# A change to a kernel

A Trainium2 kernel in Tile. Each change is traced through the code before it is run; then its result is given, and at the end why.

## The inputs

From the reference program:

~~~python
D_MODEL = 2048
BATCH = 1
SEQ = 512
DEPTH = 2
D_MIX = D_MODEL
CONV_W = D_MIX // 4
CONV_K = 3
SB_HEADS = 8
SB_HD = 128
SB_W = SB_HEADS * SB_HD
SB_BLOCK = 128
GLA_HEADS = 4
GLA_W = D_MIX - CONV_W - SB_W
GLA_DV = GLA_W // GLA_HEADS
GLA_DK = GLA_DV // 2
GLA_LR = 16
GLA_TAU = 16.0
GLA_CHUNK = 64
EPS = 1e-6
IN_SPLITS = (CONV_W,) * 4 + (SB_W,) * 4 + (GLA_HEADS * GLA_DK,) * 2 + (GLA_W,) * 2 + (GLA_LR,)
N_IN = sum(IN_SPLITS)
kernel_name = "hybrid_conv_stickbreak_gla_parallel"
_drawn_inputs = setup_inputs
def setup_inputs(seed: int = 0) -> dict:
    key = jax.random.key(seed)
    ks = jax.random.split(key, 12)
    f32 = jnp.float32
    n = lambda k, shape: jax.random.normal(k, shape, f32)
    x = n(ks[0], (BATCH, SEQ, D_MODEL))
    norm_g = 1.0 + 0.02 * n(ks[1], (DEPTH, D_MODEL))
    w_in = n(ks[2], (DEPTH, D_MODEL, N_IN)) * D_MODEL ** -0.5
    conv_w = n(ks[3], (DEPTH, CONV_K, CONV_W)) * CONV_K ** -0.5
    conv_b = 0.02 * n(ks[4], (DEPTH, CONV_W))
    sb_qn_g = 1.0 + 0.02 * n(ks[5], (DEPTH, SB_HD))
    sb_kn_g = 1.0 + 0.02 * n(ks[6], (DEPTH, SB_HD))
    gla_w_up = n(ks[7], (DEPTH, GLA_LR, GLA_HEADS * GLA_DK)) * GLA_LR ** -0.5
    gla_b_up = 0.02 * n(ks[8], (DEPTH, GLA_HEADS * GLA_DK))
    gla_on_g = 1.0 + 0.02 * n(ks[9], (DEPTH, GLA_DV))
    w_out = n(ks[10], (DEPTH, D_MIX, D_MODEL)) * (D_MIX ** -0.5) * 0.5
    return {"x": x, "norm_g": norm_g, "w_in": w_in, "conv_w": conv_w, "conv_b": conv_b,
            "sb_qn_g": sb_qn_g, "sb_kn_g": sb_kn_g, "gla_w_up": gla_w_up, "gla_b_up": gla_b_up,
            "gla_on_g": gla_on_g, "w_out": w_out}
def setup_inputs(seed=0):
    import zlib
    import numpy as np
    out = dict(_drawn_inputs(seed))
    spreads = {}
    factors = {'norm_g': 4.135,
     'conv_b': 26.472,
     'sb_qn_g': 35.278,
     'sb_kn_g': 35.661,
     'gla_b_up': 63.602,
     'gla_on_g': 64.0}
    for name, (base, spread) in spreads.items():
        noise = np.random.default_rng([zlib.crc32(name.encode()), seed]).standard_normal(out[name].shape)
        drawn = base * np.exp(spread * noise) if base else spread * noise
        out[name] = __import__('jax').numpy.asarray(drawn.astype(out[name].dtype))
    for name, factor in factors.items():
        out[name] = (out[name] * factor).astype(out[name].dtype)
    return out
~~~

## The kernel

This version passes the check below. Parts that the changes do not touch are left out, as marked.

~~~python
import concourse.bass as bass
import concourse.tile as tile
from concourse import bass_isa, mybir
from concourse._compat import with_exitstack
F32 = mybir.dt.float32
F16 = mybir.dt.float16
BF16 = mybir.dt.bfloat16
I32 = mybir.dt.int32
U8 = mybir.dt.uint8
AF = mybir.ActivationFunctionType
ALU = mybir.AluOpType
AX = mybir.AxisListType
LNEXP = "natural_log_exp_and_others"
PSUM = bass.MemoryType.PSUM
DRAM = bass.MemoryType.DRAM
P = 128
EPS = 1e-6
TAU = 16.0
XBITS = 7.0
RED = bass_isa.ReduceOp
MAGIC = 12582912.0
CV_H, CV_B, CV_C, CV_G = 0, 512, 1024, 1536
SB_Q, SB_K, SB_V, SB_G = 2048, 3072, 4096, 5120
GL_Q, GL_K, GL_V, GL_G, GL_LR = 6144, 6400, 6656, 7168, 7680
CHUNKS = ((((3, 0), (2, 512)), (3, 2)), (((0, 0), (1, 128)), (0, 1)))
SEVEN = {"gla": (), "conv0": (1,), "sb": (1,2), "conv1": (0,), "out": (2, 3, 4, 5, 6)}
@with_exitstack
def hybrid_trunk(ctx, tc, x, norm_g, w_in, conv_w, conv_b, sb_qn_g, sb_kn_g,
                 gla_w_up, gla_b_up, gla_on_g, w_out, out):
    nc = tc.nc
    V, S, G, T = nc.vector, nc.scalar, nc.gpsimd, nc.tensor
    depth, D = norm_g.shape
    seq = x.shape[1]
    KT = D // P
    NT = seq // P
    HK = KT // 2
    GW = 256
    LR = 16
    GX = GW + LR
    QK4 = HK // 2
    WT = QK4 * GX
    NG = D // GW
    const = ctx.enter_context(tc.tile_pool(name="const", bufs=1))
    stage = ctx.enter_context(tc.tile_pool(name="stage", bufs=4))
    wpool = ctx.enter_context(tc.tile_pool(name="wpool", bufs=6))
    big = ctx.enter_context(tc.tile_pool(name="big", bufs=2))
    work = ctx.enter_context(tc.tile_pool(name="work", bufs=2))
    small = ctx.enter_context(tc.tile_pool(name="small", bufs=2))
    psp = ctx.enter_context(tc.tile_pool(name="psp", bufs=3, space=PSUM))
    psz = ctx.enter_context(tc.tile_pool(name="psz", bufs=2, space=PSUM))
    psm = ctx.enter_context(tc.tile_pool(name="psm", bufs=1, space=PSUM))
    dram = ctx.enter_context(tc.tile_pool(name="dram", bufs=1, space=DRAM))
    uid = [0]
    def nm(s):
        uid[0] += 1
        return f"{s}_{uid[0]}"
    def sm(n, tag, bufs=None):
        return small.tile([P, n], F32, tag=tag, name=nm(tag), bufs=bufs)
    def wk(shape, tag, bufs=None, dt=F32):
        return work.tile(shape, dt, tag=tag, name=nm(tag), bufs=bufs)
    def newbig(tag, shape, dt):
        return big.tile(shape, dt, tag="big", name=nm(tag))
    def bank(pool, tag):
        return pool.tile([P, 512], F32, tag=tag, name=nm("ps" + tag))
    def bank2():
        return psz.tile([P, 2, 512], F32, tag="z", name=nm("psz"))
    S.preload_act_table_set(LNEXP)
    xin = x.rearrange("b s d -> (b s) d")
    xs = dram.tile([seq, D], F32, tag="xs", name="xs")
    mixd = dram.tile([KT, P, seq], F32, tag="mixd", name="mixd")
    xt = [newbig("x", [P, 2, D], F32) for _ in range(2)]
    def xload(t):
        nc.sync.dma_start(xt[t // 2][:, t % 2, :], xin[t * P:(t + 1) * P, :])
    grow = wk([4, D // 4], "e")
    nc.sync.dma_start(grow, norm_g[0].rearrange("(r c) -> r c", r=4))
    ngr = const.tile([P, depth, KT], F32, tag="ngr", name="ngr")
    S.dma_start(ngr, norm_g.rearrange("l (p k) -> p l k", k=KT))
    xload(0)
    order = tc.manual_schedule(engines={mybir.EngineType.DVE, mybir.EngineType.Activation})
    order.__enter__()
    ones = const.tile([P, 1], F32, tag="ones", name="ones")
    V.memset(ones, 1.0)
    epst = const.tile([P, 1], F32, tag="epst", name="epst")
    V.memset(epst, EPS)
    colno = wk([P, P], "th", 2)
    V.tensor_tensor_scan(colno, ones.to_broadcast([P, P]), ones.to_broadcast([P, P]), -1.0, ALU.mult, ALU.add)
    parno = wk([P, 32], "raw")
    V.transpose(parno, colno[:, :32])
    for q in range(1, 4):
        qs = slice(32 * q, 32 * q + 32)
        V.tensor_scalar(parno[qs], parno[qs], 32.0 * q, None, ALU.add)
    pno = parno[:, :1]
    ident = const.tile([P, P], F32, tag="ident", name="ident")
    V.tensor_scalar(ident, colno, pno, None, ALU.is_equal)
    LEV = [64, 32, 16, 8, 4, 2, 1, 0]
    masks = const.tile([P, len(LEV), P], U8, tag="masks", name="masks")
    def make_masks():
        bits = wk([P, 2, P], "e", dt=I32)
        V.tensor_copy(bits[:, 0, :], colno)
        V.tensor_copy(bits[:, 1, :], pno.to_broadcast([P, P]))
        V.tensor_tensor(bits[:, 0, :], bits[:, 0, :], bits[:, 1, :], ALU.bitwise_xor)
        far = bits[:, 1, :].bitcast(F32)
        V.tensor_copy(far, bits[:, 0, :])
        V.tensor_scalar(bits[:, 1, :], bits[:, 1, :], 0x7F800000, None, ALU.bitwise_and)
        for li, h in enumerate(LEV):
            V.tensor_scalar(masks[:, li, :], far, float(h), None, ALU.is_equal)
    avg = const.tile([P, 1], F32, tag="avg", name="avg")
    G.memset(avg, 1.0 / P)
    HT = P // 2
    def gains(l):
        gb = [wk([P, D // 2], "g") for _ in range(2)]
        for h in range(2):
            S.dma_start(gb[h], norm_g[l, h * (D // 2):(h + 1) * (D // 2)].partition_broadcast(P))
        return gb
    NP = depth * (12 + 4 + 1 + 1 + 2 + 1)
    prow = wk([NP, P], "e")
    base = {}
    rows = []
    r = 0
    for nm_, ap, n in (
        ("cw", conv_w.rearrange("l j (k c) -> (l j k) c", c=P), depth * 12),
        ("cb", conv_b.rearrange("l (k c) -> (l k) c", c=P), depth * 4),
# ... lines 123 to 130 left out
    par = const.tile([P, NP], F32, tag="par", name="par")
    def pcol(k, i):
        return par[:, base[k] + i:base[k] + i + 1]
    def allmax(src, n, tag):
        gm = sm(n, tag + "gm")
        G.partition_all_reduce(gm, src, P, RED.absmax)
        return gm
    def pow2(dst, m, lift, tag):
        c = sm(dst.shape[-1], tag + "pc")
        V.tensor_scalar(c, m, 2.0 ** -90, None, ALU.max)
        V.tensor_scalar(c.bitcast(I32), c.bitcast(I32), 0x7F800000, None, ALU.bitwise_and)
        V.tensor_scalar(dst, c, 2.0 ** lift, None, ALU.mult)
    def rsqrt(dst, src, scale, n, tag):
        r0 = sm(n, tag + "r0")
        S.activation(r0, src, AF.Ln, scale=scale, bias=epst)
        S.activation(r0, r0, AF.Exp, scale=-0.5)
        m = sm(n, tag + "rm")
        V.tensor_scalar(m, src, scale, EPS, ALU.mult, ALU.add)
        t = sm(n, tag + "rt")
        V.scalar_tensor_tensor(t, r0, -0.5, r0, ALU.mult, ALU.mult)
        V.tensor_tensor(t, t, m, ALU.mult)
        V.scalar_tensor_tensor(dst, t, 1.5, r0, ALU.add, ALU.mult)
    identb = const.tile([P, P], BF16, tag="identb", name="identb")
    V.tensor_copy(identb, ident)
    gb = []
    g3 = wk([4, 3, D // 4], "qp", 1, BF16)
    def gain_bits(i):
        S.activation(g3[:, i, :], grow, AF.Copy)
        if i < 2:
            V.tensor_tensor(grow, grow, g3[:, i, :], ALU.subtract)
    gps_ = [bank2(), bank2()]
    def spread(h):
        for a in range(2):
            r = 2 * h + a
            for i in range(3):
                T.matmul(gps_[h][:, a, :], identb[:4, r:r + 1].to_broadcast([4, P]), g3[:, i, :], start=i == 0,
                         stop=i == 2)
    def gain_copy(h):
        gb.append(wk([P, D // 2], "g"))
        S.activation(gb[h], gps_[h].rearrange("p a c -> p (a c)"), AF.Copy)
    xun = const.tile([P, depth], F32, tag="xun", name="xun")
    kg = const.tile([P, depth, P], F32, tag="kg", name="kg")
    zun = const.tile([P, depth], F32, tag="zun", name="zun")
    nzun = const.tile([P, depth], F32, tag="nzun", name="nzun")
    nbu = const.tile([P, depth, 2], F32, tag="nbu", name="nbu")
    onmax = const.tile([P, depth], F32, tag="onmax", name="onmax")
    gmx = sm(depth, "gmx")
    gain_bits(0)
    V.tensor_reduce(gmx, ngr, AX.X, ALU.max, apply_absolute_value=True)
    gps = bank(psm, "m")
    T.transpose(gps[:depth, :P], gmx, ident)
    gtop = sm(depth + 1, "gtop")
    gain_bits(1)
# ... lines 184 to 186 left out
    V.tensor_reduce(gtop[:depth, depth:], gps[:depth, :P], AX.X, ALU.max)
    V.tensor_scalar(gtop[:depth, :depth], ident[:depth, :depth], gtop[:depth, depth:], None, ALU.mult)
    T.matmul(gps[:, P:P + depth], ones[:depth].to_broadcast([depth, P]), gtop[:depth, :depth], start=True, stop=True)
    pow2(xun, gps[:, P:P + depth], -XBITS, "x")
    xsc = const.tile([P, depth], F32, tag="xsc", name="xsc")
    xub = const.tile([P, depth], F32, tag="xub", name="xub")
    V.tensor_scalar(xub, xun.bitcast(I32), 1.0, (50 - 127 - MAGIC) * 2.0 ** 23, ALU.mult, ALU.add)
    V.tensor_scalar(xsc.bitcast(I32), xun.bitcast(I32), -1.0, float(254 << 23), ALU.mult, ALU.add)
    negi = wk([P, P], "ga", dt=F16)
    V.tensor_scalar(negi, ident, -1.0, None, ALU.mult)
    cmask = const.tile([P, P], BF16, tag="cmask", name="cmask")
    V.tensor_scalar(cmask, colno, pno, -1e30, ALU.is_ge, ALU.mult)
    def layer_consts():
        pps = bank(psm, "m")
        T.transpose(pps[:, :NP], prow, ident[:NP, :NP])
        V.tensor_copy(par, pps[:, :NP])
        for l in range(depth):
            V.tensor_reduce(onmax[:, l:l + 1], pcol("on", l), AX.X, ALU.max, apply_absolute_value=True)
            V.tensor_scalar(onmax[:, l:l + 1], onmax[:, l:l + 1], float(P) ** 0.5, None, ALU.mult)
            gq = sm(2, "kg")
            V.scalar_tensor_tensor(gq[:, 0:1], pcol("qn", l), float(P) ** -0.5, pcol("kn", l), ALU.mult, ALU.mult)
            V.tensor_scalar(gq[:, 1:2], allmax(gq[:, 0:1], 1, "k"), 2.0 ** -20, None, ALU.max)
            pow2(zun[:, l:l + 1], gq[:, 1:2], -20.0, "k")
            V.tensor_scalar(nzun[:, l:l + 1], zun[:, l:l + 1], -1.0, None, ALU.mult)
            V.reciprocal(gq[:, 1:2], zun[:, l:l + 1])
            dg = wk([P, P], "e")
            V.tensor_scalar(gq[:, 0:1], gq[:, 0:1], gq[:, 1:2], 2.0 ** -10, ALU.mult, ALU.mult)
            V.tensor_scalar(dg, ident, gq[:, 0:1], None, ALU.mult)
            T.matmul(pps[:, (l + 1) * P:(l + 2) * P], ones.to_broadcast([P, P]), dg, start=True, stop=True)
            V.tensor_copy(kg[:, l, :], pps[:, (l + 1) * P:(l + 2) * P])
            V.tensor_scalar(nbu[:, l, :], par[:, base["bu"] + 2 * l:base["bu"] + 2 * l + 2], -1.0, None, ALU.mult)
    specs = []
    modes = []
    def plan(l, src, cols, seven):
        specs.append((l, src, cols))
        modes.append(seven)
    for l in range(depth):
        for n, cols in enumerate(([(GL_V, GW)], [(GL_V + GW, GW), (GL_LR, LR)], [(GL_Q, GW)], [(GL_K, GW)],
                                  [(GL_G, GW)], [(GL_G + GW, GW)])):
            plan(l, w_in, cols, n in SEVEN["gla"])
        for j in range(2):
            if j:
                for jj in range(4):
                    for n, c0 in ((2, SB_Q), (3, SB_K), (0, SB_V), (1, SB_G)):
                        plan(l, w_in, [(c0 + jj * GW, GW)], n in SEVEN["sb"])
            for n, c0 in enumerate((CV_H, CV_C, CV_G, CV_B)):
                plan(l, w_in, [(c0 + j * GW, GW)], n in SEVEN["conv1" if j else "conv0"])
        for gi in range(NG):
            plan(l, w_out, [(gi * GW, GW)], gi in SEVEN["out"])
    ratio = {}
    loaded = {}
    cursor = [0]
    def load(i):
        with tc.high_priority():
            load_(i)
    staged, peak, scales = {}, {}, {}
    def junk(n):
        return wk([P, HK * GW], "junk", 1, dt=U8)[:, :n]
    def fetch(i):
        l, src, cols = specs[i]
        staged[i] = st = []
        for h in range(2):
            s_ = stage.tile([P, HK, GW], F32, tag="st", name=nm("st"))
            c0 = cols[0][0]
            nc.sync.dma_start(
                s_, src[l, h * HK * P:(h + 1) * HK * P, c0:c0 + GW].rearrange("(k p) n -> p k n", p=P))
            st.append(s_)
        if len(cols) > 1:
            c0, w = cols[1]
            staged[i, 2] = s_ = wk([P, KT, LR], "ga")
            nc.sync.dma_start(s_, src[l, :, c0:c0 + w].rearrange("(k p) n -> p k n", p=P))
    def wmax(i, h):
        if h == 0:
            peak[i] = sm(2 + len(specs[i][2]) // 2, "wm")
        S.activation(junk(HK * GW).rearrange("p (k n) -> p k n", k=HK), staged[i][h], AF.Square,
                     accum_out=peak[i][:, h:h + 1])
        if h and len(specs[i][2]) > 1:
            S.activation(junk(KT * LR).rearrange("p (k n) -> p k n", k=KT), staged[i, 2], AF.Square,
                         accum_out=peak[i][:, 2:3])
    def wscale(i):
        l, src, cols = specs[i]
        m = sm(1, "wq")
        if i:
# ... lines 270 to 274 left out
            V.tensor_scalar(m, gm[:, 0:1], gm[:, 1:2], 2.0 ** -120, ALU.add, ALU.max)
        else:
            ps = bank(psm, "m")[:, :1]
            pk = peak.pop(i)
            for j, (a, b) in enumerate(((ones, pk[:, 0:1]), (ones, pk[:, 1:2]), (pk[:, 2:3], pk[:, 2:3]))):
                T.matmul(ps, a.to_broadcast([P, P]), b, start=j == 0, stop=j == 2)
            V.tensor_scalar(m, ps, 2.0 ** -120, None, ALU.max)
        V.tensor_scalar(m, m.bitcast(I32), 2.0 ** -24, MAGIC, ALU.mult, ALU.add)
        sc = sm(1, "ws")
        V.tensor_scalar(sc.bitcast(I32), m, -(2.0 ** 23), (MAGIC + 204) * 2.0 ** 23, ALU.mult, ALU.add)
        u = sm(1, "wu", bufs=6)
        V.tensor_scalar(u.bitcast(I32), m, 2.0 ** 23, ratio[l] if src is w_out else xub[:, l:l + 1],
                        ALU.mult, ALU.add)
        loaded[i] = ([], u)
        scales[i] = sc
    def wtile(i):
        w = wpool.tile([P, 2, WT], F16, tag="w", name=nm("w"))
        loaded[i][0].append(w)
        return w
    def wpeak0(part):
        if part == 0:
            peak[0] = sm(3, "wm0")
        if part < 2:
            ks = slice(0, HK) if part == 0 else slice(HK // 2, HK)
            n = (ks.stop - ks.start) * GW
            S.activation(junk(n).rearrange("p (k n) -> p k n", n=GW), staged[0][part][:, ks, :GW], AF.Square,
                         accum_out=peak[0][:, part:part + 1])
        else:
            V.tensor_reduce(peak[0][:, 2:3], staged[0][1][:, :HK // 2, :GW], AX.XY, ALU.max,
                            apply_absolute_value=True)
    def quarter(i, q, hl):
        n = sum(c[1] for c in specs[i][2])
        return loaded[i][0][q][:, hl, :QK4 * n].rearrange("p (k n) -> p k n", n=n)
    def staged4(i, q):
        return staged[i][q // 2][:, (q % 2) * QK4:(q % 2 + 1) * QK4, :]
    def whi0(h, q, eng):
        wtile(0)
        hi = quarter(0, 2 * h + q, 0)
        if eng is S:
            S.activation(hi, staged4(0, 2 * h + q), AF.Copy, scale=scales[0])
        else:
            V.tensor_scalar(hi, staged4(0, 2 * h + q), scales[0], None, ALU.mult)
    his = {}
    los = {}
    def whi(i, q):
        wtile(i)
        if len(specs[i][2]) > 1:
            S.activation(quarter(i, q, 0)[:, :, GW:], staged[i, 2][:, q * QK4:(q + 1) * QK4, :], AF.Copy,
                         scale=scales[i])
        his.setdefault(i, []).append(S.activation(quarter(i, q, 0)[:, :, :GW], staged4(i, q), AF.Copy, scale=scales[i]))
    def wlo(i, q):
        hi, lo = (quarter(i, q, h) for h in range(2))
        los[i] = V.scalar_tensor_tensor(lo[:, :, :GW], staged4(i, q), scales[i], hi[:, :, :GW], ALU.mult, ALU.subtract)
        if len(specs[i][2]) > 1:
            V.scalar_tensor_tensor(lo[:, :, GW:], staged[i, 2][:, q * QK4:(q + 1) * QK4, :], scales[i], hi[:, :, GW:],
                                   ALU.mult, ALU.subtract)
    def right(i):
        a, b = (staged[i][0][:, :, c * P:(c + 1) * P] for c in range(2))
        c, d = (staged[i][1][:, :, c * P:(c + 1) * P] for c in range(2))
        def part(x):
            w = wtile(i)
            hi, lo = (w[:, h, :HK * P].rearrange("p (k n) -> p k n", n=P) for h in range(2))
            his.setdefault(i, []).append(S.activation(hi, x, AF.Copy, scale=scales[i]))
            V.scalar_tensor_tensor(lo, x, scales[i], hi, ALU.mult, ALU.subtract)
# ... lines 339 to 349 left out
    def load_(i):
        with tc.issue_after(his[i - 1][min(1, len(his[i - 1]) - 1)].ins):
            for h in range(2):
                wmax(i, h)
        wscale(i)
        if modes[i]:
            right(i)
            return
        for q in range(4):
            whi(i, q)
            wlo(i, q)
    def weights():
        i = cursor[0]
        cursor[0] += 1
        if i + 2 < len(specs):
            with tc.high_priority():
                fetch(i + 2)
        if i and i + 1 < len(specs):
            load(i + 1)
        return loaded.pop(i)
# ... lines 370 to 377 left out
    def xnorm(l, t):
        tot = ssq[:, t, 0:1]
        if l:
            tot = sm(1, "xtot")
            V.tensor_reduce(tot, ssq[:, t, :], AX.X, ALU.add)
        rstd = sm(1, "xrstd")
        rsqrt(rstd, tot, 1.0 / D, 1, "x")
        rs_ = sm(1, "xrs")
        V.tensor_tensor(rs_, rstd, xsc[:, l:l + 1], ALU.mult)
        xscale[t] = rs_
    def xgain(t, h):
        xv = xt[t // 2][:, t % 2, h * (D // 2):(h + 1) * (D // 2)]
        V.scalar_tensor_tensor(xv, xv, xscale[t], gb[h], ALU.mult, ALU.mult)
    xps = {}
    def xhigh(t, h, dst):
        xv = xt[t // 2][:, t % 2, :]
        xps[t, h] = ps = bank2().rearrange("p a (k c) -> p (a k) c", c=P)
        for i in range(HK):
            k = h * HK + i
            T.matmul(ps[:, i, :], xv[:, k * P:(k + 1) * P], ident, start=i % 4 == 0, stop=True, is_transpose=True,
                     skip_group_check=True)
        S.activation(dst[0][:, h * HK:(h + 1) * HK, t, :], ps, AF.Copy)
    def xlow(t, h, dst, on_pe):
        ps = xps.pop((t, h))
        xh, xl = (a[:, h * HK:(h + 1) * HK, t, :] for a in dst)
        if not on_pe:
            V.tensor_tensor(xl, ps, xh, ALU.subtract)
            return
        for i in range(0, HK, 4):
            T.matmul(ps[:, i:i + 4, :], negi, xh[:, i:i + 4, :], start=False, stop=True, skip_group_check=True)
        S.activation(xl, ps, AF.Copy)
# ... lines 409 to 422 left out
    mix = [const.tile([P, KT, NT, P], F16, tag=f"act{i}", name=f"act{i}") for i in range(2)]
    def xsquare(t):
        S.activation(junk(D), xt[t // 2][:, t % 2, :], AF.Square, accum_out=ssq[:, t, 0:1])
# ... lines 426 to 483 left out
    def wview(w, hl, k, n):
        return w[k // QK4][:, hl, (k % QK4) * n:(k % QK4 + 1) * n]
    def project_cols():
        w, u = weights()
        ps = [bank(psp, "p") for _ in range(2)]
# ... lines 489 to 502 left out
        ps = [bank(psp, "p") for _ in range(2)]
# ... lines 504 to 514 left out
    def project_by_token(n):
        w, u = weights()
        for t in range(NT):
            o = bank(psp, "p")
            for i, (a_, part) in enumerate(((xh, 0), (xl, 0), (xh, 1))):
                for k in range(KT):
                    T.matmul(o[:, :n], a_[:, k, t, :], wview(w, part, k, n),
                             start=i == 0 and k == 0, stop=i == 2 and k == KT - 1)
            yield t, o, u
    def quarters(sums):
        def own(th, kh):
            return [a[:, kh * HK:(kh + 1) * HK, 2 * th:2 * th + 2, :] for a in mix]
        return own(0, 0), sums[1], own(0, 1), sums[0], sums[2], sums[3], own(1, 1)
# ... lines 528 to 543 left out
        def tmp(tag):
            return wk([P, 2 * P], tag, 1)
# ... lines 546 to 570 left out
    class Raw:
        unit = 1.0
        def __init__(self, dst):
            self.dst = dst
        def add(self, o, ps, s):
            V.tensor_tensor(o, ps, s, ALU.add)
        def sub(self, o, ps, s):
            V.tensor_tensor(o, ps, s, ALU.subtract)
        def first(self, ps):
            with tc.high_priority():
                S.activation(self.dst(0, 0), self.like(ps), AF.Copy)
        def last4(self, vv, ps):
            with tc.high_priority():
                V.tensor_tensor(self.dst(1, 1), self.like(vv), self.like(ps), ALU.subtract)
        def plus(self, r, c, ps, s):
            with tc.high_priority():
                V.tensor_tensor(self.dst(r, c), self.like(ps), self.like(s), ALU.add)
        def like(self, a):
            return a
    def cols7(sums, dst):
        def at(r, c):
            return dst[:, c, r * 2 * P:(r + 1) * 2 * P]
        return seven(quarters(sums), True, lambda u: Raw(at))
    class RawToks(Raw):
        def like(self, a):
            return a.rearrange("p (t c) -> p t c", c=P)
    def toks7(sums, dst):
        def at(r, c):
            return dst[:, 2 * r:2 * r + 2, c * P:(c + 1) * P]
        return seven(quarters(sums), False, lambda u: RawToks(at))
    def column_sums(pieces):
        tt = V.tensor_tensor
        for x11, x12, x21, x22 in pieces:
            tt(x22, x21, x22, ALU.subtract)
            tt(x21, x11, x21, ALU.subtract)
            tt(x11, x22, x11, ALU.subtract)
            tt(x12, x12, x11, ALU.add)
    def x_sums():
        for t in range(2):
            column_sums([(xt[0][:, t, :D // 2], xt[0][:, t, D // 2:], xt[1][:, t, :D // 2], xt[1][:, t, D // 2:])])
        where = ((1, 1), (0, 0), (1, 0), (0, 1))
        tags = iter((("g", 2), ("g", 2), ("zw", 1), ("raw", 2), ("qT", 2), ("qp", 1), ("th", 2), ("th", 2)))
        parts = {}
        for i in (0, 2, 1, 3):
            th, kh = where[i]
            for t in range(2):
                v = xt[th][:, t, kh * (D // 2):(kh + 1) * (D // 2)]
                parts[i, t] = a = wk([P, 2, D // 2], *next(tags), F16)
                S.activation(a[:, 0], v, AF.Copy)
                V.tensor_tensor(a[:, 1], v, a[:, 0], ALU.subtract)
        sums = {}
        for pair in ((0, 2), (1, 3)):
            b = newbig("s", [P, 2, 2, HK, 2, P], F16)
            for n, i in enumerate(pair):
                sums[i] = [b[:, n, hl] for hl in range(2)]
                for t in range(2):
                    for hl in range(2):
                        nc.sync.dma_start_transpose(sums[i][hl][:, :, t, :], parts[i, t][:, hl])
        return sums
    for l in range(depth):
        last = l == depth - 1
        m32 = None
        def cols(dst):
            if modes[cursor[0]]:
                u = cols7(sums, dst)
                return [dst[:, c, :] for c in range(2)], u
            return project_cols()
        def toks(tag, bufs):
            if modes[cursor[0]]:
                raw = wk([P, NT, GW], tag, bufs)
                u = toks7(sums, raw)
                return [raw[:, 2 * b:2 * b + 2, :].rearrange("p t c -> p (t c)") for b in range(2)], u, raw
            return *project_toks(), None
        def gate(mx=None):
            g = wk([P, 2, seq], "g")
            ps, u = cols(g)
            nu = sm(1, "nu")
            S.activation(nu, u, AF.Copy, scale=-1.0)
            for c in range(2):
                a = wk([P, seq], "ga")
                S.activation(a, ps[c], AF.Exp, scale=nu)
                V.tensor_scalar(a, a, 2.0 ** 62, None, ALU.min)
                S.activation(a, a, AF.Ln, bias=1.0)
                S.activation(a, a, AF.Exp, scale=-1.0)
                V.scalar_tensor_tensor(g[:, c, :], ps[c], u, a, ALU.mult, ALU.mult)
            if mx is not None:
                V.tensor_reduce(mx, g, AX.XY, ALU.max, apply_absolute_value=True)
            return g
        pmix = sm(8, "pmix")
        def mixscale(j, m, tag):
            pow2(pmix[:, j:j + 1], m, -12.0, tag)
        def spill(k, y):
            nc.sync.dma_start(mixd[k], y)
        gv = [wk([P, 2, NT, GW], "v", dt=F16) for _ in range(2)]
        gu = sm(2, "gu")
        def split_v(v, t, o):
            S.activation(v[:, 0, t, :], o, AF.Copy, scale=2.0 ** -14)
            V.scalar_tensor_tensor(v[:, 1, t, :], o, 2.0 ** -14, v[:, 0, t, :], ALU.mult, ALU.subtract)
        for t, o, u in project_by_token(GW):
            split_v(gv[0], t, o[:, :GW])
        if l == 0:
            layer_consts()
        V.tensor_scalar(gu[:, 0:1], u, 2.0 ** 35, None, ALU.mult)
        tp = bank(psm, "m")
        for t, o, u in project_by_token(GX):
            split_v(gv[1], t, o[:, :GW])
            lr = sm(LR, "lr")
            V.tensor_scalar(lr, o[:, GW:GX], u, None, ALU.mult)
            T.transpose(tp[:LR, t * P:(t + 1) * P], lr, ident)
        V.tensor_scalar(gu[:, 1:2], u, 2.0 ** 35, None, ALU.mult)
        wup = wk([LR, 2 * P], "ga")
        nc.sync.dma_start(wup, gla_w_up[l])
        lrT = wk([LR, seq], "e")
        V.tensor_copy(lrT, tp[:LR, :])
        Pc = wk([P, 2, seq], "raw")
        for p in range(2):
            gp = bank(psm, "m")
            T.matmul(gp, wup[:, p * P:(p + 1) * P], lrT, start=True, stop=True)
            bcol = par[:, base["bu"] + 2 * l + p:base["bu"] + 2 * l + p + 1]
            a = wk([P, seq], "ga")
            S.activation(a, gp, AF.Abs, bias=bcol)
            S.activation(a, a, AF.Exp, scale=-1.0)
            S.activation(a, a, AF.Ln, bias=1.0)
            r_ = wk([P, seq], "za")
            S.activation(r_, gp, AF.Relu, bias=nbu[:, l, p:p + 1], scale=-1.0)
            V.tensor_tensor(a, a, r_, ALU.add)
            for t in range(NT):
                ts_ = slice(t * P, (t + 1) * P)
                V.tensor_tensor_scan(Pc[:, p, ts_], ones.to_broadcast([P, P]), a[:, ts_], 0.0, ALU.mult, ALU.add)
        sums = None
        if any(modes[cursor[0]:cursor[0] + 30]):
            with tc.issue_after(los[cursor[0] - 1].ins):
                sums = x_sums()
        src_, tgt_ = (wk([P, 2, 2, seq], "th", 2, F16) for _ in range(2))
        att_ = wk([P, 2, 2 * seq], "qp", 1, F16)
        src16 = [[src_[:, b, i] for i in range(2)] for b in range(2)]
        tgt16 = [[tgt_[:, b, i].rearrange("p (t h c) -> p t h c", t=NT, h=2) for i in range(2)] for b in range(2)]
        att16 = [att_[:, i].rearrange("p (t h c) -> p t h c", t=NT, h=2) for i in range(2)]
        for a in src_, tgt_:
            G.memset(a, 0.0)
        nT = sm(2 * NT, "nT").rearrange("p (a t) -> p a t", a=2)
        V.tensor_scalar(nT, Pc.rearrange("p a (t c) -> p a t c", c=P)[:, :, :, P - 1], -1.0 / TAU, None, ALU.mult)
# ... lines 713 to 716 left out
        for tag in ("qT", "kT"):
            o = wk([P, 2, seq], tag)
            ps, u = cols(o)
            mx = sm(2, tag + "mx")
# ... lines 721 to 729 left out
            for c in range(2):
                S.activation(o[:, c, :], ps[c], AF.Copy, scale=s_)
            qk.append(o)
            un = sm(1, tag + "un")
# ... lines 734 to 746 left out
        def split_src(e, dst, b):
            hi, lo = (dst(a) for a in src16[b])
            S.activation(hi, e, AF.Copy)
            V.tensor_tensor(lo, e, hi, ALU.subtract)
        def split_tgt(e, b):
            for hh in range(2):
                hs = slice(hh * HT, (hh + 1) * HT)
                eh = e[hs].rearrange("p (g c) -> p g c", c=HT)
                hi, lo = (a[hs, :, hh, :] for a in tgt16[b])
                S.activation(hi, eh, AF.Copy)
                V.tensor_tensor(lo, eh, hi, ALU.subtract)
        def mm3(o, sb, ss, tb, g0, g1):
            for i, (a, b) in enumerate(((0, 0), (0, 1), (1, 0))):
                T.matmul(o, src16[sb][a][:, ss], tgt16[tb][b][:, g0:g1].rearrange("p g h c -> p (g h c)"),
                         start=i == 0, stop=i == 2)
        tsl = [slice(t * P, (t + 1) * P) for t in range(NT)]
        for p in range(2):
            Pp, q_, k_ = Pc[:, p, :], gq[:, p, :], gk[:, p, :]
            attd = wk([P, NT, 2, P], *(("zw", 1), ("raw", 2))[p])
            G.memset(attd, 0.0)
            for li, h in enumerate(LEV[:-1]):
                b = li % 2
                e = wk([P, 2, seq // 2], "e")
                def sides(a):
                    a4 = a.rearrange("p (b s j) -> p b s j", s=2, j=h)
                    return a4[:, :, 0, :], a4[:, :, 1, :]
                (P0, P1), (k0, _), (_, q1) = sides(Pp), sides(k_), sides(q_)
                e0, e1 = (e[:, i, :].rearrange("p (b j) -> p b j", j=h) for i in range(2))
                if h > 1:
                    ref = P0[:, :, h - 1:h].to_broadcast([P, seq // (2 * h), h])
                    V.tensor_tensor(e0, P0, ref, ALU.subtract)
                    V.tensor_tensor(e1, ref, P1, ALU.subtract)
                    S.activation(e, e, AF.Exp, scale=1.0 / TAU)
                    V.scalar_tensor_tensor(e0, e0, 1.0, k0, ALU.min, ALU.mult)
                    split_src(e0, lambda a: sides(a)[0], b)
                else:
                    V.tensor_tensor(e1, P0, P1, ALU.subtract)
                    S.activation(e[:, 1, :], e[:, 1, :], AF.Exp, scale=1.0 / TAU)
                    split_src(k_, lambda a: a, b)
                V.scalar_tensor_tensor(e1, e1, 1.0, q1, ALU.min, ALU.mult)
                split_tgt(e[:, 1, :], b)
                aps = bank2()[:, 0, :]
# ... lines 789 to 859 left out
                V.scalar_tensor_tensor(o_, r_, pcol("on", l), gg[p][:, hh, :], ALU.mult, ALU.mult)
                spill(12 + 2 * p + hh, o_)
        def mix_unit():
            pmx = allmax(pmix, 8, "r")
            V.tensor_reduce(pmx[:, 0:1], pmx, AX.X, ALU.max)
            ratio[l] = sm(1, "rub")
            V.tensor_scalar(ratio[l], pmx[:, 0:1].bitcast(I32), 1.0, (50 - 127 - MAGIC) * 2.0 ** 23, ALU.mult, ALU.add)
            rp = sm(1, "rpm")
            V.reciprocal(rp, pmx[:, 0:1])
            return rp
        def mix_load():
            m = [newbig("m", [P, HK, seq], F32) for _ in range(2)]
            for k0 in (0, 4, 8, 12):
                for k in range(k0, k0 + 4):
                    if k not in (2, 3, 10, 11):
                        nc.sync.dma_start(m[k // HK][:, k % HK, :], mixd[k])
            return m
        def mix_split(k, s_):
            y = m32[k // HK][:, k % HK:k % HK + 2, :]
            hi, lo = (a[:, k:k + 2].rearrange("p k t c -> p k (t c)") for a in mix)
            S.activation(hi, y, AF.Copy, scale=s_)
            V.scalar_tensor_tensor(lo, y, s_, hi, ALU.mult, ALU.subtract)
# ... lines 882 to 897 left out
        def conv_in(j, then=lambda: None, last_=lambda: None):
# ... lines 899 to 904 left out
            then()
            y = wk([P, 2, seq], "kT")
            ps, u = cols(y)
            uu = sm(1, "uu")
# ... lines 909 to 911 left out
            for c in range(2):
                ch = 2 * j + c
                def w_(i):
                    return pcol("cw", (l * 3 + i) * 4 + ch)
                V.tensor_scalar(y[:, c, :], hb[:, c, :], w_(2), pcol("cb", l * 4 + ch), ALU.mult, ALU.add)
                for d in (1, 2):
                    V.scalar_tensor_tensor(y[:, c, d:], hb[:, c, :seq - d], w_(2 - d), y[:, c, d:], ALU.mult, ALU.add)
            last_()
            return y
        def conv_out(j, y, then=lambda: None):
# ... lines 922 to 924 left out
            def limit(m):
                V.tensor_reduce(m, y, AX.XY, ALU.max, apply_absolute_value=True)
                return m
            then()
            s_ = None
            if j:
                V.tensor_scalar(bound[:, 1:2], limit(bound[:, 0:1]), loaded[cursor[0]][1], 2.0 ** 28, ALU.mult, ALU.mult)
                mixscale(j, bound[:, 1:2], "c")
                s_ = mix_unit()
            ps, u = cols(None if j else wk([P, 2, seq], "qT"))
            for c in range(2):
                V.scalar_tensor_tensor(m32[0][:, 2 + c, :] if j else y[:, c, :], ps[c], u, y[:, c, :], ALU.mult, ALU.mult)
            if not j:
                mixscale(j, limit(bound[:, 0:1]), "c")
# ... lines 939 to 942 left out
        later = []
        def go():
            if later:
                later.pop(0)()
        def attend(j, qT, kT, vh, vl, vu, g):
            th = [None, None]
            def scores(hh):
                th[hh] = wk([P, 2, 10, P], "th", 2, F16)
                for n, (qtiles, _) in enumerate(CHUNKS):
                    zw = sum((t + 1) * P for t, _ in qtiles)
                    z = bank2().rearrange("p a c -> p (a c)")
                    for t, o in qtiles:
                        for i, (a_, b_) in enumerate(((0, 0), (0, 1), (1, 0))):
                            T.matmul(z[:, o:o + (t + 1) * P], qT[:, a_, t, hh, :], kT[:, b_, :t + 1, hh, :],
                                     start=i == 0 and o % 512 == 0, stop=False, skip_group_check=True)
                        T.matmul(z[:, o + t * P:o + (t + 1) * P], identb, cmask, start=False, stop=True,
                                 skip_group_check=True)
                    a = wk([P, 896], "za")
                    parts = a.bitcast(F16)
                    a = a[:, :zw]
                    zs = zun[:, l:l + 1]
                    S.activation(a, z[:, :zw], AF.Abs, scale=zs)
                    S.activation(a, a, AF.Exp, scale=-1.0)
                    S.activation(a, a, AF.Ln, bias=1.0)
                    w = wk([P, zw], "zw", 1)
                    S.activation(w, z[:, :zw], AF.Relu, scale=zs)
                    for t, o in qtiles:
                        grow_, keep_ = (x[:, o:o + (t + 1) * P][:, ::-1] for x in (w, a))
                        V.tensor_tensor_scan(keep_, grow_, keep_, 0.0, ALU.add, ALU.add)
                    V.scalar_tensor_tensor(w, z[:, :zw], zs, a, ALU.mult, ALU.subtract)
                    S.activation(w, w, AF.Exp)
                    wh, wl = parts[:, :zw], parts[:, 896:896 + zw]
                    S.activation(wh, w, AF.Copy, scale=2.0 ** 14)
                    V.scalar_tensor_tensor(wl, w, 2.0 ** 14, wh, ALU.mult, ALU.subtract)
                    for i, part in enumerate((wh, wl)):
                        nc.sync.dma_start_transpose(th[hh][:, i, 7 * n:7 * n + zw // P, :], part)
            def values(hh):
                hs = slice(hh * P, (hh + 1) * P)
                op = bank(psm, "m").rearrange("p (t c) -> p t c", c=P)
                k = 4 + 2 * j + hh
                y = wk([P, NT, P], "e") if m32 is None else \
                    m32[k // HK][:, k % HK, :].rearrange("p (t c) -> p t c", c=P)
                for n, (qtiles, cols) in enumerate(CHUNKS):
                    at = {t: 7 * n + o // P for t, o in qtiles}
                    top, q0 = max(at), min(at)
                    for kt in range(top + 1):
                        ts_ = [t for t in cols if t >= kt]
                        first = at[ts_[0]] + kt
                        step = at[cols[1]] - at[cols[0]]
                        c0 = 2 * n + cols.index(ts_[0])
                        for i, (a_, b_) in enumerate(((vh, 0), (vh, 1), (vl, 0))):
                            T.matmul(op[:, c0:c0 + len(ts_), :], a_[:, kt, hs],
                                     th[hh][:, b_, first:first + (len(ts_) - 1) * step + 1:step, :],
                                     start=n == i == kt == 0, stop=n == 1 and i == 2 and kt == top,
                                     skip_group_check=True)
                for n, (_, cols) in enumerate(CHUNKS):
                    q0 = min(cols)
                    a = op[:, 2 * n:2 * n + 2, :]
                    V.scalar_tensor_tensor(y[:, q0:q0 + 2, :], a[:, ::-1, :] if cols[0] > cols[1] else a, vu,
                                           g[:, hh, q0 * P:(q0 + 2) * P].rearrange("p (t c) -> p t c", c=P),
                                           ALU.mult, ALU.mult)
                if m32 is None:
                    spill(k, y.rearrange("p t c -> p (t c)"))
            later.extend((lambda: scores(0), lambda: scores(1), lambda: values(0), lambda: values(1)))
        for j in range(4):
            bm = sm(2, "bm")
            qkT = []
            for gain in (None, kg[:, l, :]):
                ps, u, raw = toks("raw", 2)
                sq = sm(8, "qs")
                made = raw is not None
                raw = raw if made else wk([P, NT, GW], "raw")
                for b in range(2):
                    rb = raw[:, 2 * b:2 * b + 2, :]
                    if not made:
                        S.activation(rb, ps[b].rearrange("p (a c) -> p a c", a=2), AF.Copy)
                    e = wk([P, 2 * GW], "e")
                    S.activation(e, rb.rearrange("p a c -> p (a c)"), AF.Square)
                    V.tensor_reduce(sq[:, 4 * b:4 * b + 4], e.rearrange("p (a c) -> p a c", c=P), AX.X, ALU.add)
                u2 = sm(1, "qu2")
                V.tensor_scalar(u2, u, u, 1.0 / P, ALU.mult, ALU.mult)
                rs = sm(8, "qr")
                rsqrt(rs, sq, u2, 8, "q")
                V.tensor_scalar(rs, rs, u, None, ALU.mult)
                if gain is None:
                    r8 = raw.rearrange("p a (h c) -> p (a h) c", c=P)
                    V.tensor_tensor(r8, r8, rs.rearrange("p (a o) -> p a o", o=1).to_broadcast([P, 8, P]), ALU.mult)
                else:
                    for t in range(NT):
                        for hh in range(2):
                            rp = raw[:, t, hh * P:(hh + 1) * P]
                            V.scalar_tensor_tensor(rp, rp, rs[:, 2 * t + hh:2 * t + hh + 1], gain, ALU.mult, ALU.mult)
                top = 2.0 ** 10 if gain is None else 1.0
                parts = wk([P, 2, NT * GW], "qp", 1, F16)
                S.activation(parts[:, 0], raw.rearrange("p t c -> p (t c)"), AF.Copy, scale=top)
                V.scalar_tensor_tensor(parts[:, 1], raw.rearrange("p t c -> p (t c)"), top, parts[:, 0],
                                       ALU.mult, ALU.subtract)
                nT_ = wk([P, 2, NT, 2, P], "kT" if qkT else "qT", dt=F16)
                for i in range(2):
                    nc.sync.dma_start_transpose(nT_[:, i].rearrange("p t h c -> p (t h) c"), parts[:, i])
                qkT.append(nT_)
                go()
            ps, u, _ = toks("raw", 2)
            vhl = wk([P, 2, NT, GW], "v", dt=F16)
            vh, vl = vhl[:, 0], vhl[:, 1]
            for b in range(2):
                bs = slice(2 * b, 2 * b + 2)
                v3 = ps[b].rearrange("p (a c) -> p a c", a=2)
                S.activation(vh[:, bs, :], v3, AF.Copy, scale=2.0 ** -14)
                V.scalar_tensor_tensor(vl[:, bs, :], v3, 2.0 ** -14, vh[:, bs, :], ALU.mult, ALU.subtract)
            vu = sm(1, "vu")
            S.activation(vu, u, AF.Copy)
            go()
            g = gate(bm[:, 1:2])
            m = sm(1, "sbm")
            V.tensor_scalar(m, bm[:, 1:2], vu, 2.0 ** 28, ALU.mult, ALU.mult)
            mixscale(2 + j, m, "b")
            attend(j, *qkT, vh, vl, vu, g)
            go()
        def load_mix():
            nonlocal m32
            m32 = mix_load()
            go()
        y = conv_in(1, go, load_mix)
        s_ = conv_out(1, y, go)
        while later:
            go()
        LATE = (10, 11, 2, 3)
        for k in (0, 4, 6, 8, 12, 14, 10, 2):
            mix_split(k, s_)
        if any(modes[cursor[0]:cursor[0] + NG]):
            sums = mix_sums(s_)
        if not last:
            xt = [newbig("x", [P, 2, D], F32) for _ in range(2)]
            ssq = sm(NT * NG, "ssq").rearrange("p (t g) -> p t g", g=NG)
            gb = gains(l + 1)
        res_src = xin if l == 0 else xs
        def land(gi, dst, t, n, c0, w, ot):
            to = out[0] if last else xs
            nc.sync.dma_start(to[t * P:(t + n) * P, c0:c0 + w].rearrange("(t p) c -> p t c", p=P), dst)
            if not last:
                if ot is not None:
                    nc.sync.dma_start(xt[t // 2][:, t % 2:t % 2 + n, c0:c0 + w], dst)
        def square(gi, t, dst):
            S.activation(junk(GW), dst, AF.Square, accum_out=ssq[:, t, gi:gi + 1])
        def place(gi, t, n, c0, w, ot):
            if ot is not None:
                o = c0 - gi * GW
                return ot[:, t:t + n, o:o + w]
            return xt[t // 2][:, t % 2:t % 2 + n, c0:c0 + w]
        def finish(gi, t, n, ps, u, rt, ot):
            dst = place(gi, t, n, gi * GW, GW, ot)
            V.scalar_tensor_tensor(dst, ps.rearrange("p (a c) -> p a c", c=GW)[:, :n, :], u, rt[:, t:t + n, :],
                                   ALU.mult, ALU.add)
            land(gi, dst, t, n, gi * GW, GW, ot)
            if not last:
                for i in range(n):
                    square(gi, t + i, dst[:, i, :])
        class Residual:
            def __init__(self, gi, u, rt, ot):
                self.gi, self.unit, self.rt, self.ot = gi, u, rt, ot
            def at(self, r, c):
                return (place(self.gi, 2 * r, 2, self.gi * GW + c * P, P, self.ot),
                        self.rt[:, 2 * r:2 * r + 2, c * P:(c + 1) * P])
            def like(self, a):
                return a.rearrange("p (t c) -> p t c", c=P)
            def add(self, o, ps, s):
                V.scalar_tensor_tensor(o, ps, self.unit, s, ALU.mult, ALU.add)
            def sub(self, o, ps, s):
                V.scalar_tensor_tensor(o, ps, self.unit, s, ALU.mult, ALU.subtract)
            def first(self, ps):
                dst, r = self.at(0, 0)
                with tc.high_priority():
                    V.scalar_tensor_tensor(dst, self.like(ps), self.unit, r, ALU.mult, ALU.add)
            def last4(self, vv, ps):
                self.nu = sm(1, "nu")
                S.activation(self.nu, self.unit, AF.Copy, scale=-1.0)
                dst, r = self.at(1, 1)
                V.tensor_tensor(r, self.like(vv), r, ALU.add)
                with tc.high_priority():
                    V.scalar_tensor_tensor(dst, self.like(ps), self.nu, r, ALU.mult, ALU.add)
            def plus(self, r_, c, ps, s):
                dst, r = self.at(r_, c)
                V.tensor_tensor(r, self.like(s), r, ALU.add)
                with tc.high_priority():
                    V.scalar_tensor_tensor(dst, self.like(ps), self.unit, r, ALU.mult, ALU.add)
        for gi in range(NG):
            rt = wk([P, NT, GW], "qT")
            S.dma_start(rt, res_src[:, gi * GW:(gi + 1) * GW].rearrange("(t p) c -> p t c", p=P))
            ot = wk([P, NT, GW], "kT") if last or gi < 2 else None
            if modes[cursor[0]]:
                seven(quarters(sums), False, lambda u: Residual(gi, u, rt, ot))
# ... lines 1135 to 1140 left out
            elif gi == NG - 1:
                for t, o, u in project_by_token(GW):
                    finish(gi, t, 1, o[:, :GW], u, rt, ot)
                    if not last:
                        with tc.high_priority():
                            xprep(l + 1, t, mix)
            else:
                ps, u = project_toks(LATE if gi < 2 else ())
                for b in range(2):
                    finish(gi, 2 * b, 2, ps[b], u, rt, ot)
_INS = ["x", "norm_g", "w_in", "conv_w", "conv_b", "sb_qn_g", "sb_kn_g",
        "gla_w_up", "gla_b_up", "gla_on_g", "w_out"]
_OUTS = [((1, 512, 2048), "float32")]
def kernel(**inputs):
# ... lines 1155 to 1161 left out
    for name in _INS:
        a = _np.ascontiguousarray(inputs[name])
        arrays[f"in_{name}_dram"] = a
        args.append(nc.dram_tensor(f"in_{name}_dram", a.shape, _mybir.dt.from_np(a.dtype), kind="ExternalInput").ap())
    for i, (shape, dtype) in enumerate(_OUTS):
        dt = _mybir.dt.from_np(_np.dtype(dtype))
        args.append(nc.dram_tensor(f"out_{i}_dram", shape, dt, kind="ExternalOutput").ap())
# ... lines 1169 to 1174 left out
~~~

## The check

Each version is built for the chip and then run in the instruction-level simulator with its race detector on. The run must end, and the outputs must be finite and agree with the reference within bounds. A version can fail by a data race, a semaphore race, a deadlock, NaN or inf, wrong values, a read of memory that it has not written, or a refusal by the build. The simulator fills memory that was never written with NaN and refuses most reads of bytes that still belong to an earlier tile. Tile gives a tile its slot at its first write; tiles of one tag take their slots in the order in which the code first writes them, while other ready work may be reordered; a deadlock over slots is found when the kernel is built. The race detector takes semaphore waits and drains, with what follows from them, as order. Queue order serves between TensorE's matmuls and transposes, except in the row-tile case below; on another engine it does not order a compute instruction's write after an earlier compute instruction's read, whatever the distance. It also counts as data races, when nothing orders them, two engines on one PSUM bank and 32-partition quadrant, reads included; two matmuls from different row tiles of one tiling mode into one bank and quadrant; and two Pool instructions in which different Q7 cores both read or both write the same 16 partitions, the cores being counted from each operand's start partition. A wait on an engine's compute instruction covers its earlier compute instructions. Most reads of SBUF or PSUM bytes last written under another tensor's name are refused, padding included.

## Change 1, to the kernel above

~~~diff
--- before.py
+++ after.py
@@ -22,6 +22,7 @@
 CV_H, CV_B, CV_C, CV_G = 0, 512, 1024, 1536
 SB_Q, SB_K, SB_V, SB_G = 2048, 3072, 4096, 5120
 GL_Q, GL_K, GL_V, GL_G, GL_LR = 6144, 6400, 6656, 7168, 7680
+ORDER = (((0, SB_V), (2, SB_Q), (3, SB_K), (1, SB_G)), ((2, SB_Q), (3, SB_K), (0, SB_V), (1, SB_G)))
 CHUNKS = ((((3, 0), (2, 512)), (3, 2)), (((0, 0), (1, 128)), (0, 1)))
 SEVEN = {"gla": (), "conv0": (1,), "sb": (1,2), "conv1": (0,), "out": (2, 3, 4, 5, 6)}
 @with_exitstack
@@ -94,7 +95,14 @@
     V.tensor_scalar(ident, colno, pno, None, ALU.is_equal)
     LEV = [64, 32, 16, 8, 4, 2, 1, 0]
     masks = const.tile([P, len(LEV), P], U8, tag="masks", name="masks")
+    pick = const.tile([P, 3], F32, tag="pick", name="pick")
     def make_masks():
+        V.memset(pick, 0.0)
+        for i in range(3):
+            V.memset(pick[32 * i:32 * i + 32, i:i + 1], 1.0)
+        end = slice(96, 128)
+        V.tensor_scalar(pick[end, 1:2], pno[end], 112.0, None, ALU.is_ge)
+        V.tensor_scalar(pick[end, 0:1], pno[end], 112.0, None, ALU.is_lt)
         bits = wk([P, 2, P], "e", dt=I32)
         V.tensor_copy(bits[:, 0, :], colno)
         V.tensor_copy(bits[:, 1, :], pno.to_broadcast([P, P]))
@@ -227,7 +235,7 @@
         for j in range(2):
             if j:
                 for jj in range(4):
-                    for n, c0 in ((2, SB_Q), (3, SB_K), (0, SB_V), (1, SB_G)):
+                    for n, c0 in ORDER[min(jj, 1)]:
                         plan(l, w_in, [(c0 + jj * GW, GW)], n in SEVEN["sb"])
             for n, c0 in enumerate((CV_H, CV_C, CV_G, CV_B)):
                 plan(l, w_in, [(c0 + j * GW, GW)], n in SEVEN["conv1" if j else "conv0"])
@@ -671,21 +679,40 @@
         if l == 0:
             layer_consts()
         V.tensor_scalar(gu[:, 0:1], u, 2.0 ** 35, None, ALU.mult)
-        tp = bank(psm, "m")
+        wup = wk([P, 2 * P], "ga")
+        nc.sync.dma_start(wup, gla_w_up[l].rearrange("(o r) c -> o r c", o=1).to_broadcast([P // LR, LR, 2 * P]))
+        lr = sm(NT * LR, "lr").rearrange("p (t r) -> p t r", r=LR)
         for t, o, u in project_by_token(GX):
             split_v(gv[1], t, o[:, :GW])
-            lr = sm(LR, "lr")
-            V.tensor_scalar(lr, o[:, GW:GX], u, None, ALU.mult)
-            T.transpose(tp[:LR, t * P:(t + 1) * P], lr, ident)
+            V.tensor_scalar(lr[:, t], o[:, GW:GX], u, None, ALU.mult)
         V.tensor_scalar(gu[:, 1:2], u, 2.0 ** 35, None, ALU.mult)
-        wup = wk([LR, 2 * P], "ga")
-        nc.sync.dma_start(wup, gla_w_up[l])
-        lrT = wk([LR, seq], "e")
-        V.tensor_copy(lrT, tp[:LR, :])
+        part = wk([P, 2 * P], "e", dt=BF16)
+        wst = wk([P, 2 * P], "za", dt=BF16)
+        for i in range(3):
+            S.activation(part, wup, AF.Copy)
+            if i == 0:
+                V.tensor_scalar(wst, part, pick[:, 0:1], None, ALU.mult)
+            else:
+                V.scalar_tensor_tensor(wst, part, pick[:, i:i + 1], wst, ALU.mult, ALU.add)
+            if i < 2:
+                V.tensor_tensor(wup, wup, part, ALU.subtract)
+        stack = wk([P, NT, P // LR, LR], "e", dt=BF16)
+        for i, bs in enumerate((slice(0, 6, 2), slice(1, 6, 2), slice(6, 8))):
+            n = 3 if i < 2 else 2
+            S.activation(stack[:, :, bs, :], lr.rearrange("p t (o r) -> p t o r", o=1).to_broadcast([P, NT, n, LR]),
+                         AF.Copy)
+            if i < 2:
+                V.tensor_tensor(lr, lr, stack[:, :, i, :], ALU.subtract)
+        tp = bank(psm, "m")
+        for t in range(NT):
+            T.matmul(tp[:, t * P:(t + 1) * P], stack[:, t].rearrange("p b r -> p (b r)"), identb, start=t == 0,
+                     stop=t == NT - 1, skip_group_check=True)
+        lrT = wk([P, seq], "e", dt=BF16)
+        S.activation(lrT, tp, AF.Copy)
         Pc = wk([P, 2, seq], "raw")
         for p in range(2):
             gp = bank(psm, "m")
-            T.matmul(gp, wup[:, p * P:(p + 1) * P], lrT, start=True, stop=True)
+            T.matmul(gp, wst[:, p * P:(p + 1) * P], lrT, start=True, stop=True)
             bcol = par[:, base["bu"] + 2 * l + p:base["bu"] + 2 * l + p + 1]
             a = wk([P, seq], "ga")
             S.activation(a, gp, AF.Abs, bias=bcol)
@@ -1004,8 +1031,23 @@
                 if m32 is None:
                     spill(k, y.rearrange("p t c -> p (t c)"))
             later.extend((lambda: scores(0), lambda: scores(1), lambda: values(0), lambda: values(1)))
+        def value_group():
+            ps, u, _ = toks("raw", 2)
+            vhl = wk([P, 2, NT, GW], "v", dt=F16)
+            vh, vl = vhl[:, 0], vhl[:, 1]
+            for b in range(2):
+                bs = slice(2 * b, 2 * b + 2)
+                v3 = ps[b].rearrange("p (a c) -> p a c", a=2)
+                S.activation(vh[:, bs, :], v3, AF.Copy, scale=2.0 ** -14)
+                V.scalar_tensor_tensor(vl[:, bs, :], v3, 2.0 ** -14, vh[:, bs, :], ALU.mult, ALU.subtract)
+            vu = sm(1, "vu")
+            S.activation(vu, u, AF.Copy)
+            go()
+            return vh, vl, vu
         for j in range(4):
             bm = sm(2, "bm")
+            if j == 0:
+                vh, vl, vu = value_group()
             qkT = []
             for gain in (None, kg[:, l, :]):
                 ps, u, raw = toks("raw", 2)
@@ -1042,17 +1084,8 @@
                     nc.sync.dma_start_transpose(nT_[:, i].rearrange("p t h c -> p (t h) c"), parts[:, i])
                 qkT.append(nT_)
                 go()
-            ps, u, _ = toks("raw", 2)
-            vhl = wk([P, 2, NT, GW], "v", dt=F16)
-            vh, vl = vhl[:, 0], vhl[:, 1]
-            for b in range(2):
-                bs = slice(2 * b, 2 * b + 2)
-                v3 = ps[b].rearrange("p (a c) -> p a c", a=2)
-                S.activation(vh[:, bs, :], v3, AF.Copy, scale=2.0 ** -14)
-                V.scalar_tensor_tensor(vl[:, bs, :], v3, 2.0 ** -14, vh[:, bs, :], ALU.mult, ALU.subtract)
-            vu = sm(1, "vu")
-            S.activation(vu, u, AF.Copy)
-            go()
+            if j:
+                vh, vl, vu = value_group()
             g = gate(bm[:, 1:2])
             m = sm(1, "sbm")
             V.tensor_scalar(m, bm[:, 1:2], vu, 2.0 ** 28, ALU.mult, ALU.mult)
~~~

### Trace

1. The hunks, in diff order.
   - `ORDER`: group order per `jj`; V comes first for `jj == 0`, the old order otherwise.
   - `pick`: const [128,3] F32, filled in `make_masks` by memsets and two compares on `pno[96:128]`.
   - `plan`: the four SB groups are planned from `ORDER[min(jj, 1)]`.
   - Low-rank gate: `wup` becomes [128,256] (tag "ga"), loaded before the loop by a broadcast DMA. `lr` becomes one [128,4,16] tile. New tiles are `part`, `stack` ("e", BF16) and `wst` ("za", BF16); `lrT` ("e") becomes [128,512] BF16. `tp` (psm "m") is written by four matmuls, and the `gp` matmul contracts 128 rows.
   - `value_group`: the V code becomes a function, called first for `j == 0` and after Q and K otherwise.

2. Values in `pick`. `colno` is a scan from -1 adding 1, so each row is 0..127. Transposing its first 32 columns in 32x32 blocks and adding 32q makes `pno` the partition number. After the zero memset, column i is 1 on partitions 32i..32i+31 for i=0,1,2. On 96..127, column 1 is 1 from 112 up and column 0 is 1 below 112; column 2 stays 0. Every row has exactly one 1. All starts are 0, 32, 64 or 96, and input and output of each compare both start at 96.

3. Is `pick` written before `wst` reads it? The call of `make_masks` is in lines left out. It reads `colno`, tag "th" with two slots. `x_sums` writes two "th" tiles in layer 0, and `src_`, `tgt_` follow, so the read of `colno` likely comes ahead of those in the passing version. Hence the call likely lies before `x_sums`. Between the start of the layer loop and `x_sums` every line is printed, `layer_consts` included, and none calls `make_masks`. The call therefore likely precedes the layer loop, with `pick` complete by then. The new compares read `pno` ahead of the existing read `V.tensor_copy(bits[:, 1, :], pno...)`, so `parno` is still alive.

4. The split arithmetic. `stack` has blocks b=0..7 of 16 columns.
   - i=0: `slice(0, 6, 2)` writes high parts to blocks 0,2,4, n=3; then `lr` loses block 0.
   - i=1: blocks 1,3,5 take middle parts; then `lr` loses `stack[:, :, 1, :]`, a middle block.
   - i=2: blocks 6,7 take low parts, n=2.

   All eight blocks are written. `wst` holds w-high on blocks 0,1, w-mid on 2,3, w-low on 4,5, w-high on 6 and w-mid on 7. The products present are (hi,mid)x(high,mid,low) plus low x (high,mid). Only low x low is missing, about 2^-32 relative, so three BF16 parts keep close to F32 accuracy. Each `wst` row gets one nonzero addend, so accumulating in BF16 rounds nothing.

5. Do `wup` rows match? The source [1,16,256] broadcast to [8,16,256] gives row r to partition 16o+r, the order of `(b r)` in `stack`. The destination is written as [128,256] while the source is three-dimensional with equal element count and equal flat order. Whether the builder accepts unlike shapes is not decided by a printed line; the Trainium skill does not say. On the chip, a source may repeat elements, and the destination names each element once.

6. The `tp` bank. Matmul t computes `stack[:, t]`.T times identity: K=128 tokens, M=128, columns 128t..128t+127. t=0 starts the bank and clears its bits; t=1..3 find their columns clear and overwrite. The Trainium skill's PSUM page states exactly that: the first start clears the whole bank, and a later matmul overwrites where the bit is clear, for disjoint columns. `lrT` then reads 512 written columns on all 128 partitions; the values are BF16 numbers, so the copy is exact. `gp` reads full [128] operands, none of it unwritten: `wst` at i=0 is a full write.

7. Slots of "m" (one). `layer_consts` takes `pps` in layer 0 and finishes with copies before `tp` is written. Then `tp`, `gp` p=0 and `gp` p=1 follow one another. `tp` is released by the `lrT` copy, which needs the four matmuls and an "e" slot.

8. Slots of "ga" (two). Could `wup`, now earlier, wait for something behind it? In layer 0 the previous holders are `negi` and `staged[1, 2]`. `weights()` for i=1 pops `loaded[1]`, and it is the first thing after the `wup` line that could produce it; it loads only 2 there. So the preparation of spec 1 was issued before `wup`. In layer 1 the first `project_by_token(GW)` calls `load(i + 1)`, which reads the extra staged tile, also ahead. `negi` serves layer 0's x preparation, also ahead. Afterwards `a` for p=0 and p=1 follow; `wup`'s last read is the i=2 copy, ahead of both.

9. Slots of "e" and "za". "e": `part`, `stack`, `lrT`; the third reuses `part`, whose last reader is the i=2 combine on DVE, issued earlier. "za": `wst`, then `r_` p=0, then `r_` p=1, which can take `wst`'s slot. The p=1 `gp` matmul, its last reader, precedes that Relu and does not depend on it. No cycle appears.

10. Sizes and legality. `wst` 512 B, `stack` 1 KiB and `lrT` 1 KiB fit in tags already sized by 2 KiB or 3.5 KiB tiles. The growth is `lr` 64 to 256 B over two slots and the small `pick`; the total cannot be formed from the printed lines. The broadcast activation has [4, 3, 16] free dims, three besides the partition. PSUM is read by ScalarE and written in F32. Mixed F32/BF16 DVE subtracts occur in `gain_bits` already.

11. Ordering of repeated writes to `part`, `wup` and `lr` between ACT and DVE: the pairs are whole-tile dependencies that Tile tracks and gives semaphores. In-place `lr` and `wst` read and write the same elements in step.

12. Group order. Planned sequence for jj=0: V, Q, K, G; consumption for j=0: `value_group`, two gains (Q, K), `gate` (G). For j=1..3: Q, K, V, G on both sides. `modes` travels with each spec through `n`, so Q and G stay seven-product and V stays plain. The neighbouring pairs plain-plain, plain-seven and seven-seven all occurred before; the bodies of `right` and `seven` are partly left out.

13. Does early V upset "v" or `later`? "v" has two slots holding the `gv` tiles, whose GLA use precedes the SB loop, as before. `later` is empty for all of j=0 until `attend`, so the moved `go()` does nothing. In j=1 the pops are scores(1), values(0), values(1), unchanged. `u` is copied to `vu` at once, so its rotating slot is not held; `vh, vl, vu` are passed into `attend` by value.

14. Weighing: no fault follows from the printed lines. The riskiest new access is the broadcast `wup` load, with equal element order but an unlike written shape. For memory, the read of `pick` rests on `make_masks` likely preceding `x_sums`, judged by `colno`. A pass is forecast, with a build refusal over the DMA shape as the main remaining risk.

Verdict before the run: it passes the check (chance of passing: 84 in 100).

### Result

The version passed the check. It also gave the right result on a Trainium2 chip.

## Why change 1 passed

A near version deadlocked:

~~~text
DeadlockException: Deadlock detected!
Tile th_139_1028 (needed by I-1031, InstMemset from kernel.py::737) is waiting for a slot of tag 'th' of pool 'work' (bufs=2); all of that tag's slots are held by th_135_1004, th_136_1007.
Tile psm_126_965 (needed by I-966, InstMatmult from kernel.py::715) is waiting for a slot of tag 'm' of pool 'psm' (bufs=1); all of that tag's slots are held by psm_123_952.
Tile za_125_958 (needed by I-959, InstActivation from kernel.py::722) is waiting for a slot of tag 'za' of pool 'work' (bufs=2); all of that tag's slots are held by za_118_929, za_121_949.
[cut]
~~~

From that version to this one:

~~~diff
--- before.py
+++ after.py
@@ -25,5 +25,5 @@
 ORDER = (((0, SB_V), (2, SB_Q), (3, SB_K), (1, SB_G)), ((2, SB_Q), (3, SB_K), (0, SB_V), (1, SB_G)))
 CHUNKS = ((((3, 0), (2, 512)), (3, 2)), (((0, 0), (1, 128)), (0, 1)))
-SEVEN = {"gla": (), "conv0": (0, 1, 2, 3), "sb": (0, 1), "conv1": (), "out": (2, 3, 4, 5, 6)}
+SEVEN = {"gla": (), "conv0": (1,), "sb": (1,2), "conv1": (0,), "out": (2, 3, 4, 5, 6)}
 @with_exitstack
 def hybrid_trunk(ctx, tc, x, norm_g, w_in, conv_w, conv_b, sb_qn_g, sb_kn_g,
@@ -708,5 +708,5 @@
             T.matmul(tp[:, t * P:(t + 1) * P], stack[:, t].rearrange("p b r -> p (b r)"), identb, start=t == 0,
                      stop=t == NT - 1, skip_group_check=True)
-        lrT = wk([P, seq], "za", dt=BF16)
+        lrT = wk([P, seq], "e", dt=BF16)
         S.activation(lrT, tp, AF.Copy)
         Pc = wk([P, 2, seq], "raw")
~~~

The gate stage could most easily have closed on itself through tag "za", which has two slots. `wst` stays live until the `gp` matmul of p=1. That matmul needs the single "m" slot, which frees only after the `S.activation(r_, gp, AF.Relu, ...)` of p=0 has read the first `gp`. `r_` itself needs a "za" slot. With `lrT = wk([P, seq], "e", dt=BF16)` only `wst` holds "za" across both trips, so `r_` of p=0 takes the other slot, the first `gp` is released, and the second matmul can run.

The near version put `lrT` in "za". Both `wst` and `lrT` then wait for the p=1 matmul, so no slot is left for `r_`. The message fits: za_125_958, needed by the Activation I-959, waits on za_118_929 and za_121_949 (likely `wst` and `lrT`). psm_126_965, needed by the Matmult I-966, waits on psm_123_952 (likely the two `gp` tiles). The waiting `InstMemset` of th_139_1028 is likely a consequence further down the queues. The slot counts come from the code's `bufs` and the message; that a slot frees only after its tile's last access is how Tile releases a tile, and the message agrees with it. The `SEVEN` edit is not needed for this cycle; that edit alone was not run.

The trace in hindsight. The forecast was right. Steps 7 and 9 decide it: "m" has one slot, and "za" holds `wst`, then the two `r_` tiles. Step 9 argued only the p=1 Relu; the trip that can lock is p=0, whose `r_` needs the slot beside `wst`. That slot is free, so the conclusion stands, but the link from "za" to "m" was not drawn.

Recounted: eight blocks with only low x low missing, 512 B and two 1 KiB tiles, `lr` 64 to 256 B, and the j=1 pops.

Step 14 named the `wup` load as riskiest; the pass settles step 5's shape doubt. Step 3 rests on the left-out call of `make_masks`, and step 12 on partly left-out `right` and `seven`.

To carry over. When a change gives a new tile a shared tag inside a loop that also turns over a one-slot PSUM tag, count the tiles of that tag which stay live until the loop's last matmul. At least one slot must remain for the tile whose writer frees the PSUM bank on the first trip.
